# A change to a kernel

A Trainium2 kernel in raw Bass. Each change is traced through the code before it is run; then its result is given, and at the end why.

## The inputs

From the reference program:

~~~python
D_MODEL = 1024
BATCH = 1
SEQ = 512
DEPTH = 1
DEC_BATCH = 1
DEC_SEQ = 512
PAST_LEN = 128
GRID_W = 64
N_MIXERS = 3
EPS = 1e-6
NA_HEADS = 16
NA_HEAD_DIM = D_MODEL // NA_HEADS
NA_MAX_KH = 8
NA_KW = 16
POOL_WINDOWS = (2, 4, 8, 16)
POOL_GROUPS = 4
POOL_GROUP_DIM = D_MODEL // POOL_GROUPS
GLA_HEADS = 4
GLA_DK = D_MODEL // 2
GLA_DV = D_MODEL
GLA_HEAD_K = GLA_DK // GLA_HEADS
GLA_HEAD_V = GLA_DV // GLA_HEADS
GLA_GATE_RANK = 16
GLA_GATE_TAU = 16.0
GLA_CHUNK = 64
GLA_IN_WIDTH = 2 * GLA_DK + 2 * GLA_DV + 2 * GLA_GATE_RANK
N_EXPERTS = 16
EC_CAPACITY = 2
D_EXPERT = 2048
kernel_name = 'hybrid_bidir_encoder_na_pool_gla_ec'
_drawn_inputs = setup_inputs
def setup_inputs(seed: int = 0) -> dict:
    key = jax.random.key(seed)
    ks = jax.random.split(key, 24)
    n_a, n_b, n_c = _mixer_counts()
    nrm = jax.random.normal
    f32 = jnp.float32
    return {
        'x_prompt': nrm(ks[0], (BATCH, SEQ, D_MODEL), f32),
        'x_sample': nrm(ks[1], (DEC_BATCH, DEC_SEQ, D_MODEL), f32),
        'norm_mix_g': 1.0 + 0.02 * nrm(ks[2], (DEPTH, D_MODEL), f32),
        'norm_ffn_g': 1.0 + 0.02 * nrm(ks[3], (DEPTH, D_MODEL), f32),
        'final_norm_g': 1.0 + 0.02 * nrm(ks[4], (D_MODEL,), f32),
        'na_w_qkv': nrm(ks[5], (n_a, D_MODEL, 3 * D_MODEL), f32) * D_MODEL ** -0.5,
        'na_rpb': 0.02 * nrm(ks[6], (n_a, NA_HEADS, 2 * NA_MAX_KH - 1, 2 * NA_KW - 1), f32),
        'na_w_o': nrm(ks[7], (n_a, D_MODEL, D_MODEL), f32) * D_MODEL ** -0.5,
        'pool_w': nrm(ks[8], (n_b, POOL_GROUPS, POOL_GROUP_DIM, POOL_GROUP_DIM), f32) * POOL_GROUP_DIM ** -0.5,
        'pool_scale': 1.0 + 0.02 * nrm(ks[9], (n_b, D_MODEL), f32),
        'gla_w_in': nrm(ks[10], (n_c, D_MODEL, GLA_IN_WIDTH), f32) * D_MODEL ** -0.5,
        'gla_w_gate_f': nrm(ks[11], (n_c, GLA_GATE_RANK, GLA_DK), f32) * GLA_GATE_RANK ** -0.5,
        'gla_b_gate_f': 0.1 * nrm(ks[12], (n_c, GLA_DK), f32),
        'gla_w_gate_b': nrm(ks[13], (n_c, GLA_GATE_RANK, GLA_DK), f32) * GLA_GATE_RANK ** -0.5,
        'gla_b_gate_b': 0.1 * nrm(ks[14], (n_c, GLA_DK), f32),
        'gla_norm_g': 1.0 + 0.02 * nrm(ks[15], (n_c, GLA_DV), f32),
        'gla_w_o': nrm(ks[16], (n_c, GLA_DV, D_MODEL), f32) * GLA_DV ** -0.5,
        'router_w': nrm(ks[17], (DEPTH, D_MODEL, N_EXPERTS), f32) * D_MODEL ** -0.5,
        'moe_w_gate': nrm(ks[18], (DEPTH, N_EXPERTS, D_MODEL, D_EXPERT), f32) * D_MODEL ** -0.5,
        'moe_w_up': nrm(ks[19], (DEPTH, N_EXPERTS, D_MODEL, D_EXPERT), f32) * D_MODEL ** -0.5,
        'moe_w_down': nrm(ks[20], (DEPTH, N_EXPERTS, D_EXPERT, D_MODEL), f32) * D_EXPERT ** -0.5,
    }
def setup_inputs(seed=0):
    import zlib
    import numpy as np
    out = dict(_drawn_inputs(seed))
    spreads = {}
    factors = {'norm_mix_g': 5.91, 'norm_ffn_g': 3.479, 'final_norm_g': 2.87, 'na_rpb': 7.863}
    for name, (base, spread) in spreads.items():
        noise = np.random.default_rng([zlib.crc32(name.encode()), seed]).standard_normal(out[name].shape)
        drawn = base * np.exp(spread * noise) if base else spread * noise
        out[name] = __import__('jax').numpy.asarray(drawn.astype(out[name].dtype))
    for name, factor in factors.items():
        out[name] = (out[name] * factor).astype(out[name].dtype)
    return out
~~~

## The kernel

This version passes the check below. Parts that the changes do not touch are left out, as marked.

~~~python
import numpy as np
import concourse.bass as bass
from concourse import mybir
from contextlib import ExitStack
F32 = mybir.dt.float32
F32R = mybir.dt.float32r
U32 = mybir.dt.uint32
ALU = mybir.AluOpType
ACT = mybir.ActivationFunctionType
AX = mybir.AxisListType
P = 128
D = 1024
T = 512
TRUNKS = 2
GRID_W = 64
ROWS = T // GRID_W
# ... lines 17 to 19 left out
HD = D // HEADS
E = 16
# ... lines 22 to 26 left out
TILES = T // P
QCOLS = GRID_W // TILES
WIN = 2 * P
WIN_COL = [min(max(QCOLS * i - KW // 2, 0), GRID_W - WIN // ROWS) for i in range(TILES)]
KIND = [0, 1, 1, 2]
GROUP = 4
GROUPS = HEADS // GROUP
GC = GROUP * HD
RAW_SLOTS = 8
SLOTS = 4
PAIR = 2048
HALF = F // 2
BANK = 512
LINE = 512
FRONT_Q = TRUNKS * GROUPS
GU_PAIRS = 8
D_PAIRS = 4
OUT_JOBS = [(f"w{n}", b) for n, b in enumerate((0, 1, 5, 0, 1, 5, 0, 1))]
STAGES = {
    "pre": [("q0", 0), ("q1", 1), ("k0", 0), ("k1", 1)],
    "first": [("v0", 5), ("v1", 0), ("q0", 1), ("q1", 5), ("k0", 0), ("k1", 1), ("t0", 5), ("t1", 0)],
    "inner": [("v0", 1), ("v1", 5), *OUT_JOBS, ("q0", 5), ("q1", 0), ("k0", 1), ("t0", 5), ("t1", 0), ("k1", 1)],
    "last": [("v0", 1), ("v1", 5), *OUT_JOBS, ("t0", 5), ("t1", 0),
             *[(f"o{n}", b) for n, b in enumerate((1, 5, 0, 1, 5, 0, 1, 5))]],
}
PAIRS = [("q", 0), ("k", 0), ("v", 0), ("q", 1), ("k", 1), ("v", 1), ("w", 0), ("q", 2), ("k", 2), ("v", 2), ("w", 1),
# ... lines 53 to 59 stand in the diff
def stage_name(g):
    return {0: "first", GROUPS - 1: "last"}.get(g, "inner") if isinstance(g, int) else "inner"
def jobs_before(b, g, bank):
    pre, first, inner, last = (sum(k == bank for _, k in STAGES[n]) for n in ("pre", "first", "inner", "last"))
    at = b * (pre + first + (GROUPS - 2) * inner + last)
    if g is None:
        return at
    return at + pre + {"first": 0, "inner": first + (g - 1) * inner, "last": first + (GROUPS - 2) * inner}[stage_name(g)]
def turn(b, g, job):
    jobs = STAGES["pre" if g is None else stage_name(g)]
    at = [n for n, _ in jobs].index(job)
    bank = jobs[at][1]
# ... lines 72 to 80 stand in the diff
    wo_v = w_o.rearrange("(k p) n -> p k n", p=P)
    with ExitStack() as ctx:
        def sb(name, shape, dt=F32):
            return ctx.enter_context(nc.sbuf_tensor(name, shape, dt))
        def sem(name):
            return ctx.enter_context(nc.semaphore(name))
        ident = sb("ident", [P, P])
        rw = sb("rw", [P, KC, E])
        aff = sb("aff", [P, TILES, TRUNKS * E])
# ... lines 90 to 100 stand in the diff
        rinv = sb("rinv", [P, 2, TILES])
        lstat = sb("lstat", [P, TRUNKS, 3, TILES])
        topv = sb("topv", [TRUNKS * E, CAP])
        topi = sb("topi", [TRUNKS * E, CAP], U32)
        topt = sb("topt", [TRUNKS * E, 3, CAP], U32)
        gv = sb("gv", [TRUNKS * E, 2, CAP])
# ... lines 107 to 113 stand in the diff
            ut_high = front.enter_context(nc.sbuf_tensor("ut_high", [P, KC * T], F32R, align_bytes=LINE))
            ut_rest = front.enter_context(nc.sbuf_tensor("ut_rest", [P, KC * T], F32R, align_bytes=LINE))
        xt_high, xt_rest = sb_line("xt_high", [P, D], F32R), sb_line("xt_rest", [P, D], F32R)
        ht_high, ht_rest = sb_line("ht_high", [P, D], F32R), sb_line("ht_rest", [P, D], F32R)
        raw_more = sb_line("raw_more", [P, 2, PAIR])
        raw = sb_line("raw", [P, SLOTS, PAIR])
        w_high = sb_line("w_high", [P, SLOTS, PAIR], F32R)
        w_rest = sb_line("w_rest", [P, SLOTS, PAIR], F32R)
        xh = sb_line("xh", [P, TILES, D])
# ... lines 123 to 133 stand in the diff
        o = early[:, 6 * T:8 * T].rearrange("p (i n) -> p i n", i=TILES)
        scores = arena[:, 3, :].rearrange("p (i k) -> p i k", i=TILES)
        pt = arena[:, 2, :]
        rt = (v[:, :, :].rearrange("p i n -> p (i n)"), arena[:, 1, :])
        squares_junk = arena[:, 3, :]
        affw = v_off[0:TRUNKS * E, 0:2, :].rearrange("e a n -> e (a n)")
        xg = xh[:, 0, :]
        raws = [raw[:, j, :] for j in range(SLOTS)] + [raw_more[:, 0, :], raw_more[:, 1, :],
                                                       early[:, 0:PAIR], early[:, PAIR:2 * PAIR]]
# ... lines 143 to 152 stand in the diff
        const_in = sem("const_in")
        rw_in = sem("rw_in")
        bias_in = [sem(f"bias_in{s}") for s in range(2)]
        xe_in = [[sem(f"xe_in{b}{i}") for i in range(TILES)] for b in range(TRUNKS)]
        xh_in = sem("xh_in")
        grow_in = sem("grow_in")
        full = {k: sem(f"full{k}") for k in (0, 1, 5)}
        free = {k: sem(f"free{k}") for k in (0, 1, 5)}
        raw_in = [sem(f"raw_in{j}") for j in range(RAW_SLOTS)]
        voff_in = sem("voff_in")
        h_out = sem("h_out")
        u_out = sem("u_out")
        gathered = sem("gathered")
        scattered = sem("scattered")
        ys_free = sem("ys_free")
        h_in = [sem(f"h_in{c}") for c in range(TRUNKS)]
        y_out = sem("y_out")
        high_done = sem("high_done")
        rest_done = sem("rest_done")
        pair_used = sem("pair_used")
        zeros_done = sem("zeros_done")
        ssq_xa, ssq_xd = sem("ssq_xa"), sem("ssq_xd")
        ssq_f = sem("ssq_f")
        rstd_x = sem("rstd_x")
        rstd_f = sem("rstd_f")
        ssq_h = sem("ssq_h")
        rstd_done = sem("rstd_done")
        var_done = sem("var_done")
        sdev_done = sem("sdev_done")
# ... lines 182 to 204 left out
        aff_done = sem("aff_done")
        afft_mm = sem("afft_mm")
        top_step = sem("top_step")
        top_done = sem("top_done")
        route_mm = sem("route_mm")
        route_done = sem("route_done")
# ... lines 211 to 221 stand in the diff
        ys_done = sem("ys_done")
        fin_done = sem("fin_done")
        block = ctx.enter_context(nc.Block())
        def body_q(e, i):
            return FRONT_Q + GU_PAIRS // SLOTS + (2 * (GU_PAIRS + D_PAIRS) // SLOTS) * e + i // SLOTS
        def body_turn(e, i):
            return GU_PAIRS // RAW_SLOTS + (2 * (GU_PAIRS + D_PAIRS) // RAW_SLOTS) * e + i // RAW_SLOTS
        def pairs_before(e):
            return SLOTS * (body_q(e, 0) - FRONT_Q)
# ... lines 231 to 240 left out
        def _(sp):
            def load(q, j, src):
                if not (isinstance(q, int) and q == 0):
                    sp.wait_ge(rest_done, SLOTS * (q - 1) + j + 1)
                sp.dma_start(raw[:, j, :].rearrange("p (k n) -> p k n", k=src.shape[1]), src).then_inc(raw_in[j], 16)
# ... lines 246 to 250 left out
            def load_pair(e, i, src):
                sp.wait_ge(rest_done, SLOTS * (body_q(e, i) - RAW_SLOTS // SLOTS) + i % SLOTS + 1)
                r = i % RAW_SLOTS
                sp.dma_start(raws[r].rearrange("p (k n) -> p k n", k=src.shape[1]), src).then_inc(raw_in[r], 16)
            def load_first(i):
                if i < SLOTS:
                    return load(FRONT_Q, i, gate_up_rows(0, 0, i))
                if i < SLOTS + 2:
                    sp.wait_ge(voff_in, 32 * TRUNKS * GROUPS)
                elif i == SLOTS + 2:
                    sp.wait_ge(s_mm, HEADS * TRUNKS)
                else:
                    wait_full(sp, TRUNKS - 1, GROUPS - 1, "t1")
                src = gate_up_rows(0, 0, i)
                sp.dma_start(raws[i].rearrange("p (k n) -> p k n", k=src.shape[1]), src).then_inc(raw_in[i], 16)
            def load_nth(n):
# ... lines 267 to 269 left out
                if what == "w":
                    src = wo_v[:, 2 * g:2 * g + 2, :]
                else:
                    c = "qkv".index(what) * D + g * GC
                    src = wqkv_v[:, :, c:c + GC]
                load(n // SLOTS, n % SLOTS, src)
            def load_bias(A):
                if A >= TRUNKS * HEADS:
                    return
                if A >= 2:
                    sp.wait_ge(max_done, TILES * (A - 1))
                sp.dma_start(bias_sb[:, A % 2, :, :].rearrange("p a k -> p (a k)"),
                             bias[(A % HEADS) * P:(A % HEADS + 1) * P, :]).then_inc(bias_in[A % 2], 16)
            for i in range(TILES):
                sp.dma_start(early_t[:, i, :], x[i * P:(i + 1) * P, :]).then_inc(xe_in[0][i], 16)
            sp.dma_start(ident[:, :], identity).then_inc(const_in, 16)
            sp.dma_start(g_col[:, :], g_mix).then_inc(const_in, 16)
            for n in range(SLOTS):
                load_nth(n)
            sp.dma_start(gf_col[:, :], g_ffn_col).then_inc(rw_in, 16)
            sp.dma_start(rw[:, :, :], router_w.rearrange("(k p) e -> p k e", p=P)).then_inc(rw_in, 16)
            load_bias(0)
            load_bias(1)
            for n in range(SLOTS, 2 * SLOTS):
                load_nth(n)
            for b in range(TRUNKS):
                n = len(PAIRS) * b + 2 * SLOTS
# ... lines 297 to 306 left out
            def load_run(e, i, rows_of, of, h, count):
                for jj in range(count):
                    load_pair(e, i + jj, rows_of(of, h, jj))
            with sp.Fori(0, E - 1) as e:
                load_run(e, 0, gate_up_rows, e, 1, GU_PAIRS)
                load_run(e, GU_PAIRS, down_rows, e, 0, D_PAIRS)
                load_run(e, GU_PAIRS + D_PAIRS, gate_up_rows, e + 1, 0, GU_PAIRS)
                load_run(e, 2 * GU_PAIRS + D_PAIRS, down_rows, e, 1, D_PAIRS)
# ... lines 315 to 329 stand in the diff
                pool.dma_start(grow[:, :], g.broadcast_to([P, D])).then_inc(grow_in, 16)
            def rows_of(buf, dram, b, lo=0, hi=TILES):
                return buf[:, lo:hi, :], dram[b * T + lo * P:b * T + hi * P, :].rearrange("(i p) d -> p i d", p=P)
            pool.wait_ge(xe_in[0][TILES - 1], 16)
            pool.dma_start(*rows_of(xh, x, 0)).then_inc(xh_in, 16)
            load_grow(g_ffn)
            for b in range(TRUNKS):
# ... lines 337 to 339 left out
                if b:
                    pool.wait_ge(u_out, 32 * b)
                    pool.wait_ge(h_out, 16 * b)
                    pool.dma_start(*rows_of(xh, x, b)).then_inc(xh_in, 16)
                if b + 1 < TRUNKS:
                    pool.wait_ge(s_mm, HEADS * (b + 1))
                    for i in range(TILES):
                        if i == TILES - 1:
                            wait_full(pool, b, GROUPS - 1, "t1")
                        pool.dma_start(early_t[:, i, :], x[(b + 1) * T + i * P:(b + 1) * T + (i + 1) * P, :]).then_inc(xe_in[b + 1][i], 16)
                for k in full:
                    pool.wait_ge(free[k], jobs_before(b + 1, None, k))
                out, src = rows_of(xh, h_dram, b)
                pool.dma_start(src, out).then_inc(h_out, 16)
                pool.wait_ge(grow_in, 16)
                for i in range(TILES):
                    pool.wait_ge(scaled, TILES * b + i + 1)
                    nc.gpsimd.tensor_tensor(arena[:, i, :], arena[:, i, :], grow[:, :], ALU.mult).then_inc(xs_done, 1)
                    if i % 2:
                        pool.wait_ge(xs_done, TILES * b + i + 1)
                        out, src = rows_of(arena, u_dram, b, i - 1, i + 1)
                        pool.dma_start(src, out).then_inc(u_out, 16)
            load_grow(g_fin)
            def gather(e):
                pool.indirect_dma_start(xg, None, u_dram, bass.IndirectOffsetOnAxis(ap=rows[:, e:e + 1], axis=0)).then_inc(gathered, 16)
            pool.sem_inc(ys_free, 1)
            pool.wait_ge(u_out, 32 * TRUNKS)
# ... lines 367 to 373 stand in the diff
                    gather(e + 1)
                if e:
                    pool.wait_ge(scattered, 16 * e)
                    pool.sem_inc(ys_free, 1)
                pool.wait_ge(ys_done, e + 2)
# ... lines 379 to 388 stand in the diff
                act.wait_ge(raw_in[j], 16 * (q + 1))
                nc.scalar.copy(w_high[:, j, :], raw[:, j, :]).then_inc(high_done, 1)
            def square(c, src, i, junk, done):
# ... lines 392 to 398 stand in the diff
                    nc.scalar.activation(scores[:, i, :], scores[:, i, :], ACT.Exp, bias=nmx[:, hh % 2, i:i + 1],
                                         accum_out=psum_row[:, hh % 2, i:i + 1]).then_inc(exp_done, 1)
            def copy_pt(A, hh):
                act.wait_ge(pt_mm, A + hh + 1)
                nc.scalar.copy(pt[:, 512:1024], bank(3)).then_inc(pt_act, 1)
            def copy_v(b, g, part):
                k = wait_full(act, b, g, f"v{part}")
                nc.scalar.copy(v[:, 2 * part:2 * part + 2, :].rearrange("p i n -> p (i n)"), bank(k)).then_inc(free[k], 1)
            def shift_v(b, g):
                wait_copied(act, b, g, "v0")
                wait_copied(act, b, g, "v1")
                act.dma_start(v_off[0:HD, :, :], v[HD:P, 0:TILES - 1, :]).then_inc(voff_in, 16)
                act.dma_start(v_off[HD:P, :, :], v[0:HD, 1:TILES, :]).then_inc(voff_in, 16)
# ... lines 412 to 415 left out
            def split_ot(b, g):
                for f in range(2):
                    k = wait_full(act, b, g, f"t{f}")
                    nc.scalar.copy(ot_high[:, f, :], bank(k)).then_inc(oth_done, 1)
            def next_high(b, g, what, last_job, q):
                wait_full(act, b, g, last_job)
                high(q, SLOT["pre" if g is None else stage_name(g)][what])
# ... lines 423 to 427 left out
            def split_x(b):
                for kc in range(KC):
                    act.wait_ge(xt_front, KC * b + kc + 1)
                    nc.scalar.activation(ut_high[:, kc * T:(kc + 1) * T], bank(NORM_BANKS[kc % 4]), ACT.Copy,
                                         scale=g_col[:, kc:kc + 1]).then_inc(uth_done, 1)
# ... lines 433 to 436 left out
            def h_squares(b, i):
                wait_copied(act, b, GROUPS - 1, f"o{2 * i}")
                wait_copied(act, b, GROUPS - 1, f"o{2 * i + 1}")
                if i:
                    act.wait_ge(ssq_h, TILES * b + i)
                square(TRUNKS + b, xh, i, squares_junk, ssq_h)
            def copy_h(b, i):
                act.wait_ge(rt_mm, TILES * b + i + 1)
                nc.scalar.copy(rt[i % 2][:, 0:BANK], bank(ROUTER_BANKS[i % 2])).then_inc(rt_act, 1)
            def scale_h(b):
                act.wait_ge(rstd_done, b + 1)
                act.wait_ge(rt_used, TILES * (b + 1))
                for i in range(TILES):
                    at = TILES * (TRUNKS + b) + i
                    nc.scalar.activation(arena[:, i, :], xh[:, i, :], ACT.Copy, scale=rstd[:, at:at + 1]).then_inc(scaled, 1)
# ... lines 452 to 519 left out
            def step_silu(s, used_by_gate_up):
                act.wait_ge(pair_used, used_by_gate_up)
                nc.scalar.activation(silu, bank(0, 2), ACT.Silu).then_inc(silu_done, 1)
            def rows_high(e):
                act.wait_ge(xt_mm, e + 1)
                nc.scalar.copy(xt_high[:, :], bank(6, 2)).then_inc(xth_done, 1)
            def hidden_high(s):
                act.wait_ge(ht_mm, s + 1)
                nc.scalar.copy(ht_high[:, :], bank(6, 2)).then_inc(hth_done, 1)
            def result(e, used_by_down):
                act.wait_ge(pair_used, used_by_down)
                act.wait_ge(ys_free, e + 1)
                nc.scalar.activation(ys, bank(4, 2), ACT.Copy, scale=gate_w[:, bass.ds(e, 1)]).then_inc(ys_done, 1)
            def highs(e, lo, hi):
                for i in range(lo, hi):
                    q, before = (FRONT_Q + i // SLOTS, 0) if e is None else (body_q(e, i), body_turn(e, i))
                    act.wait_ge(pair_used, SLOTS * (q - FRONT_Q - 1) + i % SLOTS + 1)
                    act.wait_ge(raw_in[i % RAW_SLOTS], 16 * ((FRONT_Q if i % RAW_SLOTS < SLOTS else 0) + before + 1))
                    nc.scalar.copy(w_high[:, i % SLOTS, :], raws[i % RAW_SLOTS]).then_inc(high_done, 1)
            rows_high(0)
            highs(None, SLOTS, GU_PAIRS)
            highs(0, 0, AHEAD)
            step_silu(0, GU_PAIRS)
            highs(0, AHEAD, HT_AFTER)
            hidden_high(0)
            with act.Fori(0, E - 1) as e:
                highs(e, HT_AFTER, 12)
                step_silu(2 * e + 1, pairs_before(e) + GU_PAIRS)
                rows_high(e + 1)
                highs(e, 12, 12 + HT_AFTER)
# ... lines 550 to 594 stand in the diff
                nc.vector.reciprocal(newt[:, 0, cols], sdev[:, cols]).then_inc(norm_step, 1)
                dve.wait_ge(norm_step, n + 1)
                nc.vector.tensor_tensor(newt[:, 1, cols], newt[:, 0, cols], newt[:, 0, cols], ALU.mult).then_inc(norm_step, 1)
                dve.wait_ge(norm_step, n + 2)
                nc.vector.tensor_tensor(newt[:, 2, cols], newt[:, 1, cols], var[:, cols], ALU.mult).then_inc(norm_step, 1)
# ... lines 600 to 606 stand in the diff
                nc.vector.scalar_tensor_tensor(out=dst[:, i, :], in0=src[:, i, :], scalar=rstd[:, TILES * c + i:TILES * c + i + 1],
                                               in1=grow[:, :], op0=ALU.mult, op1=ALU.mult).then_inc(done, 1)
            def biased(A, b, g, hh):
                dve.wait_ge(s_mm, A + hh + 1)
                dve.wait_ge(bias_in[hh % 2], 16 * (HEADS // 2 * b + GROUP // 2 * g + hh // 2 + 1))
                nc.vector.memset(nmx[:, hh % 2, :], 0.0)
                for i in range(TILES):
                    nc.vector.tensor_tensor_reduce(out=scores[:, i, :], in0=ps[:, 6 * BANK + i * WIN:6 * BANK + (i + 1) * WIN],
                                                   in1=bias_sb[:, hh % 2, KIND[i], :], scale=1.0, scalar=-3e38, op0=ALU.add,
                                                   op1=ALU.max, accum_out=mx[:, hh % 2, i:i + 1]).then_inc(max_done, 1)
                dve.wait_ge(max_done, TILES * (A + hh + 1))
                nc.vector.tensor_scalar(nmx[:, hh % 2, :], mx[:, hh % 2, :], -1.0, None, ALU.mult).then_inc(nmx_done, 1)
# ... lines 619 to 621 left out
            def output(A, hh):
# ... lines 623 to 626 left out
                nc.vector.tensor_tensor(o[:, :, hh * HD:(hh + 1) * HD],
                                        bank(4)[:, 0:TILES * HD].rearrange("p (i n) -> p i n", i=TILES),
                                        rinv[:, s, :].rearrange("p (i a) -> p i a", a=1).broadcast_to([P, TILES, HD]), ALU.mult).then_inc(o_done, 1)
# ... lines 630 to 632 left out
            def split_ot(b, g):
                for f in range(2):
                    k, _ = turn(b, g, f"t{f}")
                    dve.wait_ge(oth_done, 2 * (GROUPS * b + g) + f + 1)
                    nc.vector.tensor_tensor(ot_rest[:, f, :], bank(k), ot_high[:, f, :].bitcast(F32), ALU.subtract).then_inc(free[k], 1)
            def add_out(b, g, what, lo, hi):
                for n in range(lo, hi):
                    k = wait_full(dve, b, g, f"{what}{n}")
                    part = xh[:, n // 2, (n % 2) * BANK:(n % 2 + 1) * BANK]
                    nc.vector.tensor_tensor(part, bank(k), part, ALU.add).then_inc(free[k], 1)
            def x_squares(b, i):
# ... lines 644 to 647 left out
                nc.vector.tensor_tensor_reduce(out=arena[:, 2, :], in0=early_t[:, i, :], in1=early_t[:, i, :], scale=1.0,
                                               scalar=0.0, op0=ALU.mult, op1=ALU.add, accum_out=ssq[:, at:at + 1]).then_inc(ssq_xd, 1)
            def x_scale(b):
                for i in range(TILES):
                    nc.vector.tensor_scalar(early_t[:, i, :], early_t[:, i, :], rstd[:, TILES * b + i:TILES * b + i + 1], None,
                                            ALU.mult).then_inc(xe_done, 1)
            def copy_h(b, i):
                dve.wait_ge(rt_mm, TILES * b + i + 1)
                nc.vector.tensor_copy(rt[i % 2][:, BANK:2 * BANK], bank(ROUTER_BANKS[i % 2] + 1)).then_inc(rt_dve, 1)
            def split_x(b):
                for kc in range(KC):
                    dve.wait_ge(uth_done, KC * b + kc + 1)
                    nc.vector.scalar_tensor_tensor(out=ut_rest[:, kc * T:(kc + 1) * T], in0=bank(NORM_BANKS[kc % 4]),
                                                   scalar=g_col[:, kc:kc + 1], in1=ut_high[:, kc * T:(kc + 1) * T].bitcast(F32),
                                                   op0=ALU.mult, op1=ALU.subtract).then_inc(utr_done, 1)
# ... lines 663 to 734 left out
            nc.vector.tensor_tensor(rw[:, :, :], rw[:, :, :], gf_col[:, :].rearrange("p (k a) -> p k a", a=1).broadcast_to([P, KC, E]),
                                    ALU.mult).then_inc(rw_done, 1)
# ... lines 737 to 739 left out
            for b in range(TRUNKS):
                dve.wait_ge(xh_in, 16 * (b + 1))
                if b:
                    dve.wait_ge(u_out, 32 * b)
# ... lines 744 to 758 left out
                nc.vector.tensor_tensor(lg[:, :, :], logits, spread(rstd[:, TILES * (TRUNKS + b):TILES * (TRUNKS + b + 1)]), ALU.mult).then_inc(lg_step, 1)
# ... lines 760 to 762 left out
                nc.vector.tensor_tensor(lg[:, :, :], lg[:, :, :], spread(lstat[:, b, 0, :]), ALU.subtract).then_inc(lg_step, 1)
                dve.wait_ge(lexp_done, b + 1)
                nc.vector.tensor_reduce(lstat[:, b, 1, :], lg[:, :, :], AX.X, ALU.add).then_inc(aff_done, 1)
# ... lines 766 to 768 left out
                nc.vector.tensor_tensor(aff[:, :, b * E:(b + 1) * E], lg[:, :, :], spread(lstat[:, b, 2, :]), ALU.mult).then_inc(aff_done, 1)
# ... lines 770 to 797 left out
            nc.vector.tensor_scalar(rows[CAP:P, :], bank(1)[CAP:P, 3 * E:4 * E], float(T), None, ALU.add).then_inc(route_done, 1)
            def step_hidden(s):
                dve.wait_ge(silu_done, s + 1)
                nc.vector.tensor_tensor(hid, bank(2, 2), silu, ALU.mult).then_inc(hid_done, 1)
            def rows_rest(e):
                dve.wait_ge(xth_done, e + 1)
                nc.vector.tensor_tensor(xt_rest[:, :], bank(6, 2), xt_high[:, :].bitcast(F32), ALU.subtract).then_inc(xtr_done, 1)
            def hidden_rest(s):
                dve.wait_ge(hth_done, s + 1)
                nc.vector.tensor_tensor(ht_rest[:, :], bank(6, 2), ht_high[:, :].bitcast(F32), ALU.subtract).then_inc(htr_done, 1)
            def rests(e, lo, hi):
                for i in range(lo, hi):
                    rest(FRONT_Q + i // SLOTS if e is None else body_q(e, i), i % SLOTS, i % RAW_SLOTS)
            rest(FRONT_Q, SLOT["last"]["o"])
            rows_rest(0)
            rests(None, SLOTS, GU_PAIRS)
            rests(0, 0, AHEAD)
            step_hidden(0)
            with dve.Fori(0, E - 1) as e:
                rests(e, AHEAD, HT_AFTER)
                hidden_rest(2 * e)
                rests(e, HT_AFTER, 12)
                step_hidden(2 * e + 1)
                rows_rest(e + 1)
                rests(e, 12, 12 + HT_AFTER)
                hidden_rest(2 * e + 1)
                rests(e, 12 + HT_AFTER, 24)
                step_hidden(2 * e + 2)
                rests(e + 1, 0, AHEAD)
            rests(E - 1, AHEAD, HT_AFTER)
            hidden_rest(2 * E - 2)
            rests(E - 1, HT_AFTER, 12)
            step_hidden(2 * E - 1)
# ... lines 831 to 856 stand in the diff
                for part in range(3):
                    for out, lh, lr, rh, rr, start, stop in terms:
                        lhs, rhs = ((lh, rh), (lh, rr), (lr, rh))[part]
                        done = nc.tensor.matmul(out, lhs, rhs, start=start and part == 0, stop=stop and part == 2)
                return done
            def w(j, lo, n):
# ... lines 863 to 868 left out
            def pair_ready(n):
                pe.wait_ge(rest_done, n + 1)
            def project_t(b, g, job, n):
# ... lines 872 to 875 left out
                for kc in range(KC):
                    if g is None and job == "q0":
                        pe.wait_ge(utr_done, KC * b + kc + 1)
                    at = slice(kc * T, (kc + 1) * T)
                    last = products([(bank(k), *w(SLOT["pre" if g is None else stage_name(g)][job[0]], kc * GC + m * P, P),
# ... lines 881 to 915 left out
            def values(A, b, g, hh):
# ... lines 917 to 924 left out
                for i in range(TILES):
                    row = WIN_COL[i] * ROWS
# ... lines 927 to 1057 left out
            def gate_up(s, q_of):
                for i in range(GU_PAIRS):
                    j = i % SLOTS
                    pe.wait_ge(rest_done, SLOTS * q_of(i) + j + 1)
# ... lines 1062 to 1066 left out
                    last.then_inc(pair_used, 1)
            def down(s, h, q_of, lo, first=0, end=D_PAIRS, lhs=(ht_high, ht_rest)):
                pe.wait_ge(htr_done, s + 1)
                for i in range(lo + first, lo + end):
                    j = i % SLOTS
                    pe.wait_ge(rest_done, SLOTS * q_of(i) + j + 1)
# ... lines 1073 to 1077 left out
                    last.then_inc(pair_used, 1)
            def hidden_t(s):
                pe.wait_ge(hid_done, s + 1)
                for c in range(HALF // P):
                    last = nc.tensor.transpose(bank(6, 2)[:, c * P:(c + 1) * P], hid[:, c * P:(c + 1) * P], ident[:, :])
                last.then_inc(ht_mm, 1)
            rows_t(0, None)
            pe.wait_ge(xtr_done, 1)
            gate_up(0, lambda i: FRONT_Q + i // SLOTS)
            hidden_t(0)
            with pe.Fori(0, E - 1) as e:
                at = lambda s: lambda i: body_q(e, s + i)
# ... lines 1090 to 1096 left out
                down(2 * e + 1, 1, at(0), 20)
                hidden_t(2 * e + 2)
            at = lambda s: lambda i: body_q(E - 1, s + i)
            gate_up(2 * E - 1, at(0))
            pe.wait_ge(ys_done, E)
            down(2 * E - 2, 0, at(0), 8, 0, 2)
# ... lines 1103 to 1118 stand in the diff
    for i in (0, 1, 3):
        qc, kcol = QCOLS * i + q // ROWS, WIN_COL[i] + k // ROWS
        start = np.clip(qc - KW // 2, 0, GRID_W - KW)
        inside = (kcol[None] >= start[:, None]) & (kcol[None] < start[:, None] + KW)
        dr = (k % ROWS)[None] - (q % ROWS)[:, None] + KH - 1
        dc = np.where(inside, kcol[None] - qc[:, None] + KW - 1, 0)
        out.append(np.where(inside[None], rpb[:, dr, dc], np.float32(MASKED)))
    return np.ascontiguousarray(np.stack(out, 2).reshape(HEADS * P, 3 * WIN))
def kernel(x_prompt, x_sample, norm_mix_g, norm_ffn_g, final_norm_g, na_w_qkv, na_rpb, na_w_o, pool_w, pool_scale,
           gla_w_in, gla_w_gate_f, gla_b_gate_f, gla_w_gate_b, gla_b_gate_b, gla_norm_g, gla_w_o,
           router_w, moe_w_gate, moe_w_up, moe_w_down):
    import concourse.bacc as bacc
    from concourse.bass_utils import run_bass_kernel_spmd
    by_column = lambda a: np.asarray(a).reshape(ROWS, GRID_W, D).transpose(1, 0, 2).reshape(T, D)
    by_row = lambda a: np.ascontiguousarray(a.reshape(GRID_W, ROWS, D).transpose(1, 0, 2).reshape(1, T, D))
    arrays = {
        "x": np.concatenate([by_column(x_prompt), by_column(x_sample)]),
        "g_mix": np.ascontiguousarray(np.asarray(norm_mix_g).reshape(KC, P).T),
        "g_ffn_col": np.ascontiguousarray(np.asarray(norm_ffn_g).reshape(KC, P).T),
        "g_ffn": np.asarray(norm_ffn_g).reshape(1, D),
        "g_fin": np.asarray(final_norm_g).reshape(1, D),
        "w_qkv": np.asarray(na_w_qkv)[0],
        "bias": bias_layout(np.asarray(na_rpb)[0]),
        "w_o": np.asarray(na_w_o)[0],
        "router_w": np.asarray(router_w)[0],
        "w_gate": np.asarray(moe_w_gate).reshape(E * D, F),
# ... lines 1145 to 1151 stand in the diff
    y = nc.dram_tensor("y", (TRUNKS * T, D), F32, kind="ExternalOutput").ap()
    encoder_kernel(nc, *[args[n] for n in arrays], y)
    got = run_bass_kernel_spmd(nc, [arrays], core_ids=[0]).results[0]["y"]
    return by_row(got[:T]), by_row(got[T:])
~~~

## The check

Each version is built for the chip and then run in the instruction-level simulator with its race detector on. The run must end, and the outputs must be finite and agree with the reference within bounds. A version can fail by a data race, a semaphore race, a deadlock, NaN or inf, wrong values, a read of memory that it has not written, or a refusal by the build. The simulator fills memory that was never written with NaN and refuses most reads of bytes that still belong to an earlier tile.

## Change 1, to the kernel above

~~~diff
--- before.py
+++ after.py
@@ -53,7 +53,6 @@
          ("q", 3), ("k", 3), ("v", 3), ("w", 2), ("w", 3)]
 SLOT = {"pre": dict(q=0, k=1), "first": dict(v=2, q=3, k=0), "inner": dict(v=1, w=2, q=3, k=0), "last": dict(v=1, w=2, o=3)}
 FRONT_PAIRS = TRUNKS * len(PAIRS)
-ADD_BANKS = (0, 2, 6)
 ROUTER_BANKS = (2, 6)
 NORM_BANKS = (2, 3, 6, 7)
 K_BANK = 1
@@ -72,9 +71,10 @@
     return bank, jobs_before(b, g, bank) + sum(k == bank for _, k in jobs[:at])
 AHEAD = 3
 FIN_POOL = (2, 3)
+FIN_SQUARE = 6
 FIN_VECTOR = tuple(t for t in range(TRUNKS * TILES) if t not in FIN_POOL)
 HT_AFTER = 6
-def encoder_kernel(nc, x, g_mix, g_ffn_col, g_ffn, g_fin, w_qkv, bias, w_o, router_w, w_gate, w_up, w_down, identity, token_numbers, y):
+def encoder_kernel(nc, x, g_mix, g_ffn_col, g_ffn, g_fin, w_qkv, bias, w_o, router_w, w_gate, w_up, w_down, identity, y):
     h_dram = nc.dram_tensor("h_rows", [TRUNKS * T, D], F32).ap()
     u_dram = nc.dram_tensor("u_rows", [TRUNKS * T, D], F32).ap()
     wqkv_v = w_qkv.rearrange("(k p) n -> p k n", p=P)
@@ -90,11 +90,11 @@
         lg = sb("lg", [P, TILES, E])
         g_col = sb("g_col", [P, KC])
         gf_col = sb("gf_col", [P, KC])
-        ssq = sb("ssq", [P, 24])
-        var = sb("var", [P, 24])
-        sdev = sb("sdev", [P, 24])
-        rstd = sb("rstd", [P, 24])
-        newt = sb("newt", [P, 3, 24])
+        ssq = sb("ssq", [P, 28])
+        var = sb("var", [P, 28])
+        sdev = sb("sdev", [P, 28])
+        rstd = sb("rstd", [P, 28])
+        newt = sb("newt", [P, 3, 28])
         mx = sb("mx", [P, 2, TILES])
         nmx = sb("nmx", [P, 2, TILES])
         psum_row = sb("psum_row", [P, 2, TILES])
@@ -107,7 +107,6 @@
         gi = sb("gi", [TRUNKS * E, 2, CAP])
         gate_w = sb("gate_w", [P, E])
         rows = sb("rows", [P, E], U32)
-        last_row = sb("last_row", [P, 1])
         def sb_line(name, shape, dt=F32):
             return ctx.enter_context(nc.sbuf_tensor(name, shape, dt, align_bytes=LINE))
         with ExitStack() as front:
@@ -123,11 +122,13 @@
         arena = sb_line("arena", [P, TILES, D])
         early = sb_line("early", [P, TILES * D])
         v = sb_line("v", [P, TILES, GC])
-        v_off = sb_line("v_off", [P, TILES - 1, GC])
-        bias_sb = sb_line("bias_sb", [P, 2, 3, WIN])
-        ot_high = sb_line("ot_high", [P, 2, T], F32R)
-        ot_rest = sb_line("ot_rest", [P, 2, T], F32R)
         grow = sb_line("grow", [P, D])
+        with ExitStack() as attention:
+            v_off = attention.enter_context(nc.sbuf_tensor("v_off", [P, TILES - 1, GC], F32, align_bytes=LINE))
+            bias_sb = attention.enter_context(nc.sbuf_tensor("bias_sb", [P, 2, 3, WIN], F32, align_bytes=LINE))
+            ot_high = attention.enter_context(nc.sbuf_tensor("ot_high", [P, 2, T], F32R, align_bytes=LINE))
+            ot_rest = attention.enter_context(nc.sbuf_tensor("ot_rest", [P, 2, T], F32R, align_bytes=LINE))
+        h_more = sb_line("h_more", [P, TILES, D])
         early_t = early[:, :].rearrange("p (i d) -> p i d", i=TILES)
         qz = early[:, 0:4 * T].rearrange("p (a m t) -> p a m t", a=2, m=2)
         kt = early[:, 4 * T:6 * T].rearrange("p (m t) -> p m t", m=2)
@@ -143,10 +144,8 @@
         silu = xh[:, 1, :]
         hid = xh[:, 2, :]
         ys = xh[:, 3, :]
-        numbers = v[:, :, :].rearrange("p i n -> p (i n)")
-        one_hot = ot_high[:, :, :].rearrange("p f t -> p (f t)")
-        ys_high, ys_rest = ht_high, ht_rest
-        h_rows = (arena, raw[:, 0:2, :].rearrange("p j (i d) -> p (j i) d", i=2))
+        h_rows = (arena, h_more)
+        last_h = v[:, :, :].rearrange("p i n -> p (i n)")
         ps = ctx.enter_context(nc.psum_tensor("ps", [P, 8 * BANK], F32))
         def bank(b, n=1):
             return ps[:, b * BANK:(b + n) * BANK]
@@ -211,11 +210,11 @@
         xt_mm, xth_done, xtr_done = sem("xt_mm"), sem("xth_done"), sem("xtr_done")
         silu_done, hid_done = sem("silu_done"), sem("hid_done")
         ht_mm, hth_done, htr_done = sem("ht_mm"), sem("hth_done"), sem("htr_done")
-        numbers_in = sem("numbers_in")
-        last_row_done = sem("last_row_done")
-        one_hot_done = sem("one_hot_done")
-        ysh_done, ysr_done = sem("ysh_done"), sem("ysr_done")
-        add_mm = sem("add_mm")
+        last_in = sem("last_in")
+        y_pool = sem("y_pool")
+        ssq_fd, ssq_l = sem("ssq_fd"), sem("ssq_l")
+        rstd_l = sem("rstd_l")
+        last_done = sem("last_done")
         h_done = sem("h_done")
         fin_scaled = sem("fin_scaled")
         fin_pool = sem("fin_pool")
@@ -315,15 +314,10 @@
             load_run(E - 1, 0, gate_up_rows, E - 1, 1, GU_PAIRS)
             load_run(E - 1, GU_PAIRS, down_rows, E - 1, 0, D_PAIRS)
             load_run(E - 1, GU_PAIRS + D_PAIRS, down_rows, E - 1, 1, D_PAIRS)
-            sp.wait_ge(scattered, 16 * (E - 1))
-            sp.wait_ge(u_out, 32 * TRUNKS)
-            sp.wait_ge(rest_done, SLOTS * body_q(E - 1, RAW_SLOTS + 1) + 2)
-            for c in range(TRUNKS):
-                sp.dma_start(h_rows[c][:, :, :], h_dram[c * T:(c + 1) * T, :].rearrange("(i p) d -> p i d", p=P)).then_inc(h_in[c], 16)
             for n, t in enumerate(FIN_VECTOR):
                 sp.wait_ge(fin_done, n + 1)
                 sp.dma_start(y[t * P:(t + 1) * P, :], h_rows[t // TILES][:, t % TILES, :]).then_inc(y_out, 16)
-            sp.wait_ge(y_out, 16 * TRUNKS * TILES)
+            sp.wait_ge(y_out, 16 * len(FIN_VECTOR))
         @block.gpsimd
         def _(pool):
             def load_grow(g):
@@ -367,7 +361,6 @@
             pool.wait_ge(h_out, 16 * TRUNKS)
             pool.wait_ge(route_done, 1)
             gather(0)
-            pool.dma_start(numbers, token_numbers.broadcast_to([P, TRUNKS * T])).then_inc(numbers_in, 16)
             for e in range(E - 1):
                 if e + 1 < E:
                     pool.wait_ge(xt_mm, e + 1)
@@ -379,10 +372,23 @@
                 pool.indirect_dma_start(h_dram, bass.IndirectOffsetOnAxis(ap=rows[:, e:e + 1], axis=0), ys, None,
                                         compute_op=ALU.add).then_inc(scattered, 16)
             pool.wait_ge(scattered, 16 * (E - 1))
+            last_rows = bass.IndirectOffsetOnAxis(ap=rows[:, E - 1:E], axis=0)
+            for c in range(TRUNKS):
+                out, src = rows_of(h_rows[c], h_dram, c)
+                pool.dma_start(out, src).then_inc(h_in[c], 16)
+            pool.indirect_dma_start(last_h, None, h_dram, last_rows).then_inc(last_in, 16)
+            pool.wait_ge(grow_in, 16 * 2)
             for n, t in enumerate(FIN_POOL):
                 pool.wait_ge(fin_scaled, n + 1)
                 row = h_rows[t // TILES][:, t % TILES, :]
                 nc.gpsimd.tensor_tensor(row, row, grow[:, :], ALU.mult).then_inc(fin_pool, 1)
+                pool.wait_ge(fin_pool, n + 1)
+                pool.dma_start(y[t * P:(t + 1) * P, :], row).then_inc(y_pool, 16)
+            pool.wait_ge(y_pool, 16 * len(FIN_POOL))
+            pool.wait_ge(y_out, 16 * len(FIN_VECTOR))
+            pool.wait_ge(last_done, 1)
+            pool.indirect_dma_start(y, last_rows, last_h, None).then_inc(y_pool, 16)
+            pool.wait_ge(y_pool, 16 * (len(FIN_POOL) + 1))
         @block.scalar
         def _(act):
             def high(q, j):
@@ -392,7 +398,8 @@
                 nc.scalar.activation(junk, src[:, i, :], ACT.Square, accum_out=ssq[:, TILES * c + i:TILES * c + i + 1]).then_inc(done, 1)
             def root(c):
                 act.wait_ge(var_done, c + 1)
-                nc.scalar.activation(sdev[:, TILES * c:TILES * (c + 1)], var[:, TILES * c:TILES * (c + 1)], ACT.Sqrt).then_inc(sdev_done, 1)
+                cols = slice(TILES * c, TILES * (c + 1) if c < 3 * TRUNKS else TILES * c + 1)
+                nc.scalar.activation(sdev[:, cols], var[:, cols], ACT.Sqrt).then_inc(sdev_done, 1)
             def exponentials(A, hh):
                 act.wait_ge(nmx_done, A + hh + 1)
                 for i in range(TILES):
@@ -550,45 +557,63 @@
                 hidden_high(2 * e + 1)
                 highs(e, 12 + HT_AFTER, 24)
                 step_silu(2 * e + 2, pairs_before(e) + 2 * GU_PAIRS + D_PAIRS)
-                highs(e + 1, 0, HT_AFTER)
+                highs(e + 1, 0, D_PAIRS)
+                result(e, pairs_before(e) + 2 * (GU_PAIRS + D_PAIRS))
+                highs(e + 1, D_PAIRS, HT_AFTER)
                 hidden_high(2 * e + 2)
-                result(e, pairs_before(e) + 2 * (GU_PAIRS + D_PAIRS))
             highs(E - 1, HT_AFTER, 12)
             step_silu(2 * E - 1, pairs_before(E - 1) + GU_PAIRS)
-            highs(E - 1, 12, 14)
-            act.wait_ge(ht_mm, 2 * E)
-            nc.scalar.copy(xt_high[:, :], bank(6, 2)).then_inc(hth_done, 1)
-            highs(E - 1, 14, 16)
-            act.wait_ge(pair_used, pairs_before(E - 1) + GU_PAIRS + 2 * D_PAIRS)
-            nc.scalar.activation(ys_high[:, :], bank(4, 2), ACT.Copy, scale=gate_w[:, E - 1:E]).then_inc(ysh_done, 1)
-            for c in range(TRUNKS):
-                for i in range(TILES):
-                    t = TILES * c + i
-                    act.wait_ge(h_done, t + 1)
-                    if t >= 2:
-                        act.wait_ge(ssq_f, t - 1)
-                    square(4 + c, h_rows[c], i, xh[:, t % 2, :], ssq_f)
-                root(4 + c)
-            for n, t in enumerate(FIN_POOL):
+            def h_square(t):
+                c, i = t // TILES, t % TILES
+                n = t - (t > FIN_SQUARE)
+                act.wait_ge(h_in[c], 16)
+                if n >= 2:
+                    act.wait_ge(ssq_f, n - 1)
+                square(4 + c, h_rows[c], i, (xg, ys)[n % 2], ssq_f)
+            def scale(n, t):
                 c, i = t // TILES, t % TILES
                 act.wait_ge(rstd_f, c + 1)
                 nc.scalar.activation(h_rows[c][:, i, :], h_rows[c][:, i, :], ACT.Copy,
                                      scale=rstd[:, TILES * (4 + c) + i:TILES * (4 + c) + i + 1]).then_inc(fin_scaled, 1)
+            highs(E - 1, 12, 13)
+            h_square(0)
+            highs(E - 1, 13, 14)
+            h_square(1)
+            act.wait_ge(ht_mm, 2 * E)
+            nc.scalar.copy(xt_high[:, :], bank(6, 2)).then_inc(hth_done, 1)
+            h_square(2)
+            highs(E - 1, 14, 15)
+            h_square(3)
+            highs(E - 1, 15, 16)
+            root(4)
+            h_square(4)
             for n, t in enumerate(FIN_POOL):
-                act.wait_ge(fin_pool, n + 1)
-                act.dma_start(y[t * P:(t + 1) * P, :], h_rows[t // TILES][:, t % TILES, :]).then_inc(y_out, 16)
+                scale(n, t)
+            h_square(5)
+            h_square(7)
+            root(5)
+            act.wait_ge(h_done, 1)
+            act.wait_ge(ssq_f, TRUNKS * TILES - 1)
+            nc.scalar.activation(xg, last_h, ACT.Square, accum_out=ssq[:, 24:25]).then_inc(ssq_l, 1)
+            root(6)
         @block.vector
         def _(dve):
             def rest(q, j, r=None):
                 dve.wait_ge(high_done, SLOTS * q + j + 1)
                 nc.vector.tensor_tensor(w_rest[:, j, :], raws[j if r is None else r], w_high[:, j, :].bitcast(F32), ALU.subtract).then_inc(rest_done, 1)
             def one_over_rms(c):
-                cols = slice(TILES * c, TILES * (c + 1))
+                cols = slice(TILES * c, TILES * (c + 1) if c < 3 * TRUNKS else TILES * c + 1)
                 if c < TRUNKS:
                     dve.wait_ge(ssq_xa, 2 * (c + 1))
                     dve.wait_ge(ssq_xd, 2 * (c + 1))
+                elif c < 2 * TRUNKS:
+                    dve.wait_ge(ssq_h, TILES * (c % TRUNKS + 1))
+                elif c < 3 * TRUNKS:
+                    dve.wait_ge(ssq_f, TILES * (c % TRUNKS + 1) - (c % TRUNKS))
+                    if c % TRUNKS:
+                        dve.wait_ge(ssq_fd, 1)
                 else:
-                    dve.wait_ge(ssq_h if c < 2 * TRUNKS else ssq_f, TILES * (c % TRUNKS + 1))
+                    dve.wait_ge(ssq_l, 1)
                 nc.vector.tensor_scalar(var[:, cols], ssq[:, cols], 1.0 / D, EPS, ALU.mult, ALU.add).then_inc(var_done, 1)
                 dve.wait_ge(sdev_done, c + 1)
                 n = 4 * c
@@ -600,7 +625,7 @@
                 dve.wait_ge(norm_step, n + 3)
                 nc.vector.tensor_scalar(newt[:, 1, cols], newt[:, 2, cols], -0.5, 1.5, ALU.mult, ALU.add).then_inc(norm_step, 1)
                 dve.wait_ge(norm_step, n + 4)
-                done = (rstd_x, rstd_done, rstd_f)[c // TRUNKS]
+                done = (rstd_x, rstd_done, rstd_f, rstd_l)[c // TRUNKS]
                 nc.vector.tensor_tensor(rstd[:, cols], newt[:, 0, cols], newt[:, 1, cols], ALU.mult).then_inc(done, 1)
                 dve.wait_ge(done, c % TRUNKS + 1)
             def normalise(c, dst, src, i, done):
@@ -831,26 +856,31 @@
             rests(E - 1, 12, 14)
             dve.wait_ge(hth_done, 2 * E)
             nc.vector.tensor_tensor(xt_rest[:, :], bank(6, 2), xt_high[:, :].bitcast(F32), ALU.subtract).then_inc(htr_done, 1)
-            rests(E - 1, 14, 16)
-            dve.wait_ge(numbers_in, 16)
-            nc.vector.tensor_copy(last_row[:, :], rows[:, E - 1:E]).then_inc(last_row_done, 1)
-            dve.wait_ge(last_row_done, 1)
-            nc.vector.tensor_scalar(one_hot, numbers, last_row[:, 0:1], None, ALU.is_equal).then_inc(one_hot_done, 1)
-            dve.wait_ge(ysh_done, 1)
-            nc.vector.scalar_tensor_tensor(out=ys_rest[:, :], in0=bank(4, 2), scalar=gate_w[:, E - 1:E], in1=ys_high[:, :].bitcast(F32),
-                                           op0=ALU.mult, op1=ALU.subtract).then_inc(ysr_done, 1)
-            for t in range(TRUNKS * TILES):
-                row = h_rows[t // TILES][:, t % TILES, :]
-                if t % TILES == 0:
-                    dve.wait_ge(h_in[t // TILES], 16)
-                dve.wait_ge(add_mm, t + 1)
-                nc.vector.tensor_tensor(row, bank(ADD_BANKS[t % 3], 2), row, ALU.add).then_inc(h_done, 1)
+            rests(E - 1, 14, 15)
+            one_over_rms(4)
+            rests(E - 1, 15, 16)
             dve.wait_ge(grow_in, 16 * 2)
-            for c in range(TRUNKS):
-                one_over_rms(4 + c)
-                for i in range(TILES):
-                    if TILES * c + i in FIN_VECTOR:
-                        normalise(4 + c, h_rows[c], h_rows[c], i, fin_done)
+            def finish(t):
+                normalise(4 + t // TILES, h_rows[t // TILES], h_rows[t // TILES], t % TILES, fin_done)
+            finish(0)
+            finish(1)
+            dve.wait_ge(h_in[1], 16)
+            at = TILES * 4 + FIN_SQUARE
+            part = h_rows[1][:, FIN_SQUARE % TILES, :]
+            nc.vector.tensor_tensor_reduce(out=hid, in0=part, in1=part, scale=1.0, scalar=0.0, op0=ALU.mult, op1=ALU.add,
+                                           accum_out=ssq[:, at:at + 1]).then_inc(ssq_fd, 1)
+            dve.wait_ge(last_in, 16)
+            dve.wait_ge(pair_used, pairs_before(E - 1) + GU_PAIRS + 2 * D_PAIRS)
+            nc.vector.scalar_tensor_tensor(out=last_h, in0=bank(4, 2), scalar=gate_w[:, E - 1:E], in1=last_h,
+                                           op0=ALU.mult, op1=ALU.add).then_inc(h_done, 1)
+            one_over_rms(5)
+            finish(4)
+            one_over_rms(6)
+            finish(5)
+            finish(6)
+            finish(7)
+            nc.vector.scalar_tensor_tensor(out=last_h, in0=last_h, scalar=rstd[:, 24:25], in1=grow[:, :],
+                                           op0=ALU.mult, op1=ALU.mult).then_inc(last_done, 1)
         @block.tensor
         def _(pe):
             def products(terms):
@@ -1103,16 +1133,6 @@
             hidden_t(2 * E - 1)
             down(2 * E - 2, 0, at(0), 8, 2, 4)
             down(2 * E - 1, 1, at(0), 12, lhs=(xt_high, xt_rest))
-            pe.wait_ge(one_hot_done, 1)
-            pe.wait_ge(ysr_done, 1)
-            for t in range(TRUNKS * TILES):
-                if t >= 3:
-                    pe.wait_ge(h_done, t - 2)
-                for part in (ys_high, ys_rest):
-                    for n in range(2):
-                        last = nc.tensor.matmul(bank(ADD_BANKS[t % 3] + n), one_hot[:, t * P:(t + 1) * P], part[:, n * BANK:(n + 1) * BANK],
-                                                start=part is ys_high, stop=part is ys_rest)
-                last.then_inc(add_mm, 1)
 def bias_layout(rpb):
     q, k = np.arange(P), np.arange(WIN)
     out = []
@@ -1145,7 +1165,6 @@
         "w_up": np.asarray(moe_w_up).reshape(E * D, F),
         "w_down": np.asarray(moe_w_down).reshape(E * F, D),
         "identity": np.eye(P, dtype=np.float32),
-        "token_numbers": np.arange(TRUNKS * T, dtype=np.float32).reshape(1, TRUNKS * T),
     }
     nc = bacc.Bacc("TRN2", target_bir_lowering=False, num_devices=1)
     args = {n: nc.dram_tensor(n, a.shape, mybir.dt.from_np(a.dtype), kind="ExternalInput").ap() for n, a in arrays.items()}
~~~

### Trace

1. Hunks in order.
   - `ADD_BANKS` and `token_numbers` go; `FIN_SQUARE = 6` arrives.
   - `ssq`, `var`, `sdev`, `rstd`, `newt` widen to 28 columns; `last_row` goes.
   - `v_off`, `bias_sb`, `ot_high`, `ot_rest` move into a closed `attention` stack after `grow`; `h_more` follows.
   - `h_rows[1]` becomes `h_more`; `last_h` views `v`.
   - New semaphores: `last_in`, `y_pool`, `ssq_fd`, `ssq_l`, `rstd_l`, `last_done`.
   - SP loses the h loads. Pool takes them, gathers `last_h`, stores two y tiles and scatters `last_h` into `y`.
   - Scalar: `result(e)` moves up; the tail interleaves squares.
   - Vector: a new tail, with `one_over_rms(6)`.
   - Tensor: the one-hot matmuls go.

2. Space. Is there room? The named small tensors come to 512+512+512+256+32+32 = 1856 bytes, statistics 448+336, the four 32-byte tensors 128, `lstat` 96, top and gate tables 2304, `gate_w` and `rows` 128 (CAP 64): 5296. Before it was 112 less plus `last_row`, about 5188. Both round to 5632 at a 512-byte line. The large buffers after `front` closes are 16 + 16 + 96 + 48 + 4 + 4 KiB, plus attention at 3072+6144+4096+4096 = 17408: 205824. The sum is 211456 before and after, against about 212992 usable per the Trainium skill's SBUF page. `h_more` needs 16384 and fits in the freed 17408. No growth at the peak.

3. Does `h_more` overwrite live attention bytes, `affw` in `v_off` included? Its first write is `pool.dma_start(out, src).then_inc(h_in[c], 16)` after `scattered` 240. Pool has passed `route_done`, and fifteen rounds of `xt_mm` and `ys_done` stand between. Routing and attention reads precede that chain. The same holds for `v` as `last_h`, and for `arena`, whose stores to `u_dram` Pool awaited by `u_out` 64. The removed SP wait on `rest_done` protected `raw`, which is no longer a destination.

4. Moved `result(e)`. Can it stall the loop? `pairs_before(e)` = 8+24e, so it waits `pair_used` 24e+32. `highs(e + 1, 0, 4)` at i=3 waits 4*(6e+7)+4 = 24e+32, the same value. For e=0 that is 32, for e=7 200, for e=14 368. Those pairs are consumed by `down(2 * e + 1, 1, at(0), 20)`, ahead of `hidden_t(2 * e + 2)` on the tensor queue. `ys_free` e+1 arrives after scatter e-1, which needs only `result(e-1)`. `hidden_high` still follows, and banks 4-5 are released earlier. No cycle.

5. Scalar tail. Could `h_square(0)` block something it depends on? It needs `h_in[0]`, hence scatter 14, hence `result(14)`, which is in the finished loop. With `pairs_before(15)` = 368, `highs` 12, 13, 14, 15 wait 377, 378, 379, 380, meaning pairs 8 to 11. The tensor queue runs pairs 8-9, `hidden_t(2 * E - 1)`, then 10-11; their splits were issued earlier and `step_silu(2 * E - 1)` precedes.
   On Vector, `one_over_rms(4)` sits between rests 14 and 15. It needs `ssq_f` 4, given by `h_square(3)` before high 15, and `root(4)` after high 15. High 15 needs only pair 11. Rest 15 then frees the final `down`. Closed.

6. Junk buffers. Is `xg` still being read? `rows_high(15)` waited `xt_mm` 16, so the last transposes are done. `ys` is read by scatter 14; `h_in[0]` follows `scattered` 240. Squares run n = 0..6 for t = 0,1,2,3,4,5,7, alternating buffers, with waits of 1..5 from n=2. The last square waits `ssq_f` 7 before reusing `xg`. `hid` as Vector junk: `hth_done` 32 follows `ht_mm` 32, so the tensor reads of `hid` are over.

7. Statistics. Columns 16-19 serve c=4; 20-23 serve c=5, column 22 from Vector; 24 serves c=6. `one_over_rms(5)` waits `ssq_f` 8-1 = 7 and `ssq_fd` 1. For c=6, `var_done` 7, `sdev_done` 7 and `norm_step` from 24 match six earlier calls; `done` index 3 is `rstd_l`, wait 1. Both `cols` definitions give 24:25. Each column has a writer before its read. `scale=1.0, scalar=0.0` is the form used for columns of the x squares.

8. Last expert. Vector waits `last_in` 16 and `pair_used` 368+16 = 384, all sixteen tail pairs. The fused operation has one PSUM input, `bank(4, 2)`, and one SBUF input, legal under the Trainium skill's PSUM page. Then `h_done` 1 lets Scalar square `last_h`. Does the order cycle? Scalar does `root(5)` before waiting `h_done`; Vector sets `h_done` before `one_over_rms(5)`, and `one_over_rms(6)` after `finish(4)`. Each side meets its partner in order. The final multiply rewrites `last_h` only after `ssq_l`.

9. In-place finishing. `finish(0)` and `finish(1)` follow `ssq_f` 4 and rewrite tiles Scalar has read. `scale` covers tiles 2 and 3 after `rstd_f` 1; Pool multiplies after `fin_scaled`, with `grow_in` 32 held. Tiles 4-7 follow `ssq_f` 7. `fin_done` order 0,1,4,5,6,7 is exactly `FIN_VECTOR`, so SP stores the right rows.

10. DRAM. Can the scatter into `y` race the plain stores? Pool waits `y_pool` 32 and `y_out` 96, full totals of two and six stores, then `last_done` 1. The Trainium skill's DMA page says that only the full increment shows data landed and that the same queue or engine is not a substitute for waiting for it; here every overlap has such a wait. The h reads and the `last_h` gather likewise follow `scattered` 240. Row indices repeated in one scatter would be trouble, but 64 selected tokens per trunk with T added for the second half are distinct.

11. Values. Expert 15 is absent from `h_dram`, so plain rows holding its tokens are temporarily wrong in `y`. The scatter replaces them with h + gate*down, normalised by column 24 and `grow`. Rows not chosen by expert 15 are already complete. Removing the one-hot matmuls loses no contribution.

12. The riskiest new access is the indirect write into `y` over tiles stored by two queues; `pool.wait_ge(y_out, 16 * len(FIN_VECTOR))` with the `y_pool` wait closes it. The moved `result` and interleaved tail show no cycle, and the overlay of `h_more` is ordered by `scattered`. The forecast is a pass, with residual doubt in unprinted lines.

Verdict before the run: it passes the check (chance of passing: 86 in 100).

### Result

The version passed the check. It also gave the right result on a Trainium2 chip.

## Why change 1 passed

A near version read memory that it had not written, or went out of bounds:

~~~text
RuntimeError: Attempt to read data for sbuf tensor var (id: 13) accessed memory that's partially uninitialized
~~~

From that version to this one:

~~~diff
--- before.py
+++ after.py
@@ -399,5 +399,6 @@
             def root(c):
                 act.wait_ge(var_done, c + 1)
-                nc.scalar.activation(sdev[:, TILES * c:TILES * (c + 1)], var[:, TILES * c:TILES * (c + 1)], ACT.Sqrt).then_inc(sdev_done, 1)
+                cols = slice(TILES * c, TILES * (c + 1) if c < 3 * TRUNKS else TILES * c + 1)
+                nc.scalar.activation(sdev[:, cols], var[:, cols], ACT.Sqrt).then_inc(sdev_done, 1)
             def exponentials(A, hh):
                 act.wait_ge(nmx_done, A + hh + 1)
~~~

The place that could most easily break is the new single-column norm, `one_over_rms(6)`. The change widens `var` to 28 columns, but Vector's `cols` is 24:25 for c = 6, so its `tensor_scalar` writes only column 24 of the last four. `root(6)` has its own `cols`, and `TILES * c + 1` makes it 24:25 too: the `Sqrt` reads what `var_done` 7 announces and nothing more.

The near version differs only in `root`. There the read is `var[:, TILES * c:TILES * (c + 1)]`, columns 24 to 27, of which 25 to 27 have no writer. Its message names `var` as "partially uninitialized"; the reading instruction is not named, but only `root` differs, and only at c = 6 do its two slices differ, so it is the `Sqrt` of `root(6)`. The rule is the check's own: a version can fail by a read of memory that it has not written. A semaphore orders the write, but does not widen it.

The other new risks are closed in the code: `pool.wait_ge(scattered, 16 * (E - 1))` before `h_more` is filled, and the `y_pool`, `y_out` and `last_done` waits before the final scatter into `y`. The chip run gave the right result for this version; no chip run of the near version is shown.

The trace in hindsight. The forecast was right. Step 7 decided it: "Both `cols` definitions give 24:25", and column 24 is written before its read.

Step 4 is false in "which needs only `result(e-1)`": Pool first waits `xt_mm` e in that trip, then `ys_done` e+1, one more than e results supply. That extra increment is in left-out lines. `rows_high(e + 1)` has already waited for `xt_mm` e+2, so no cycle follows.

Step 5 is false in "High 15 needs only pair 11": it also waits `raw_in[7]` at 768; that load waits for pair 7's split, issued earlier.

Step 10's distinct tokens rest on the left-out selection. The pass settles the doubt of step 12 for this run.

To carry over. When a change adds a narrower last group to shared statistics columns, compare the column slice of every engine that writes or reads that group; a correct semaphore count does not show that the slices match.
